# A change to a kernel

A Trainium2 kernel in raw Bass. Each change is traced through the code before it is run; then its result is given, and at the end why.

## The inputs

From the reference program:

~~~python
D_MODEL = 1024
BATCH = 1
SEQ = 512
DEPTH = 4
CHUNK = 64
N_META = 16
N_MIXERS = 3
N_POOL_LAYERS = (DEPTH + 2) // 3
N_DIFF_LAYERS = (DEPTH + 1) // 3
N_CONV_LAYERS = DEPTH // 3
POOL_WINDOWS = (2, 4, 8, 16)
POOL_GROUP = D_MODEL // len(POOL_WINDOWS)
DA_HEADS = 8
DA_HEAD_DIM = D_MODEL // (2 * DA_HEADS)
Q_BLOCK = 128
REL_BUCKETS = 32
REL_MAX_DIST = 128
CONV_WIDTH = 31
FFN_HIDDEN = ((8 * D_MODEL + 3 * 256 - 1) // (3 * 256)) * 256
RMS_EPS = 1e-6
LN_EPS = 1e-5
SUBLN_EPS = 1e-5
kernel_name = 'hybrid_pool_diffattn_conformer_trunk'
_drawn_inputs = setup_inputs
def setup_inputs(seed: int = 0) -> dict:
    key = jax.random.key(seed)
    ks = jax.random.split(key, 32)
    D, F = D_MODEL, FFN_HIDDEN
    return {
        'x': _normal(ks[0], (BATCH, SEQ, D), 1.0),
        'meta_tokens': _normal(ks[1], (N_META, D), 1.0),
        'norm_mix_g': 1.0 + _normal(ks[2], (DEPTH, D), 0.05),
        'norm_ffn_g': 1.0 + _normal(ks[3], (DEPTH, D), 0.05),
        'final_norm_g': 1.0 + _normal(ks[4], (D,), 0.05),
        'rel_bias_table': _normal(ks[5], (REL_BUCKETS, DA_HEADS), 0.5),
        'pool_w': _normal(ks[6], (N_POOL_LAYERS, len(POOL_WINDOWS), POOL_GROUP, POOL_GROUP), POOL_GROUP ** -0.5),
        'pool_b': _normal(ks[7], (N_POOL_LAYERS, D), 0.02),
        'pool_scale': 0.5 + _normal(ks[8], (N_POOL_LAYERS, D), 0.05),
        'attn_w_qkv': _normal(ks[9], (N_DIFF_LAYERS, D, 3 * D), D ** -0.5),
        'attn_w_o': _normal(ks[10], (N_DIFF_LAYERS, D, D), D ** -0.5),
        'attn_lambda_q1': _normal(ks[11], (N_DIFF_LAYERS, DA_HEAD_DIM), 0.1),
        'attn_lambda_k1': _normal(ks[12], (N_DIFF_LAYERS, DA_HEAD_DIM), 0.1),
        'attn_lambda_q2': _normal(ks[13], (N_DIFF_LAYERS, DA_HEAD_DIM), 0.1),
        'attn_lambda_k2': _normal(ks[14], (N_DIFF_LAYERS, DA_HEAD_DIM), 0.1),
        'attn_subln_g': 1.0 + _normal(ks[15], (N_DIFF_LAYERS, 2 * DA_HEAD_DIM), 0.05),
        'conv_w_in': _normal(ks[16], (N_CONV_LAYERS, D, 2 * D), D ** -0.5),
        'conv_b_in': _normal(ks[17], (N_CONV_LAYERS, 2 * D), 0.02),
        'conv_dw_w': _normal(ks[18], (N_CONV_LAYERS, CONV_WIDTH, D), CONV_WIDTH ** -0.5),
        'conv_dw_b': _normal(ks[19], (N_CONV_LAYERS, D), 0.02),
        'conv_ln_g': 1.0 + _normal(ks[20], (N_CONV_LAYERS, D), 0.05),
        'conv_ln_b': _normal(ks[21], (N_CONV_LAYERS, D), 0.02),
        'conv_w_out': _normal(ks[22], (N_CONV_LAYERS, D, D), D ** -0.5),
        'conv_b_out': _normal(ks[23], (N_CONV_LAYERS, D), 0.02),
        'ffn_w_gate': _normal(ks[24], (DEPTH, D, F), D ** -0.5),
        'ffn_w_up': _normal(ks[25], (DEPTH, D, F), D ** -0.5),
        'ffn_w_down': _normal(ks[26], (DEPTH, F, D), F ** -0.5),
    }
def setup_inputs(seed=0):
    import zlib
    import numpy as np
    out = dict(_drawn_inputs(seed))
    spreads = {}
    factors = {'conv_b_in': 6.062, 'conv_dw_b': 3.624, 'conv_ln_b': 6.416, 'conv_b_out': 4.35}
    for name, (base, spread) in spreads.items():
        noise = np.random.default_rng([zlib.crc32(name.encode()), seed]).standard_normal(out[name].shape)
        drawn = base * np.exp(spread * noise) if base else spread * noise
        out[name] = __import__('jax').numpy.asarray(drawn.astype(out[name].dtype))
    for name, factor in factors.items():
        out[name] = (out[name] * factor).astype(out[name].dtype)
    return out
~~~

## The kernel

This version passes the check below. Parts that the changes do not touch are left out, as marked.

~~~python
import itertools
import math
from contextlib import ExitStack
import numpy as np
import concourse.bass as bass
from concourse import mybir
F32 = mybir.dt.float32
F32R = mybir.dt.float32r
I32 = mybir.dt.int32
ALU = mybir.AluOpType
ACT = mybir.ActivationFunctionType
ds = bass.ds
P = 128
D = 1024
SEQ = 512
META = 16
TOK = META + SEQ
HALF = TOK // 2
NB = D // P
PAIRS = NB // 2
NF = 2816 // P
HEADS = 8
HEAD_DIM = 64
BUCKETS = 32
MAX_DIST = 128
# ... lines 26 to 46 left out
QT = SEQ // P
RMS_EPS, LN_EPS, SUBLN_EPS = 1e-6, 1e-5, 1e-5
LAM_INIT = 0.8 - 0.6 * math.exp(-0.3 * 1)
SLOT = 1024
# ... lines 51 to 60 left out
EARLY = HEADS - 2
LATE_TILES = 4
EARLY_BANKS = (0, 2, 0, 0, 2, 0, 2, 0)
LATE_BANKS = (4, 6, 2, 0, 4, 6, 4, 6)
STRIP = 32
STACK = 2 * STRIP + META
GROUPS = {5: (0, 6), HEADS - 1: (6, HEADS)}
MASKED = -1e30
LOWEST = -3e38
RSQRT_SEED = 0x5F3759DF
CUBIC = math.sqrt(0.375)
DVE_TILES = 2
# ... lines 73 to 80 left out
ROWS = 50
(R_POOL0, R_FFN0, R_ATTN, R_FFN1, R_CONV, R_LN, R_FFN2, R_POOL3, R_FFN3) = range(9)
SUMS_OF_ROWS = (R_POOL0,)
# ... lines 84 to 92 left out
        ratio = np.log(np.float32(n) / np.float32(exact)) / np.float32(math.log(MAX_DIST / exact))
# ... lines 94 to 105 left out
    cols, first = [], {}
    def phase(name, sizes):
        first[name] = len(cols)
# ... lines 109 to 136 left out
class Memory:
    def __init__(self, nc, ctx):
# ... lines 139 to 142 left out
        new = Placer(nc, base, end)
# ... lines 144 to 164 left out
        new = Placer(nc, keep, end)
# ... lines 166 to 176 left out
        new = Placer(nc, z_lo_at, z_lo_at + 4 * TILES * D)
        self.bands_raw = new("bands_raw", [P, 4, LOW0])
        new = Placer(nc, keep, z_lo_at)
        self.row_squares = new("row_squares", [P, TILES, D])
        new = Placer(nc, keep, end)
# ... lines 182 to 192 left out
        new = Placer(nc, keep + 4 * 4 * TOK, keep + 4 * 8 * TOK)
        self.x_low = new("x_low", [P, 4 * TOK])
        new = Placer(nc, keep + 4 * 12 * TOK, keep + 4 * 16 * TOK)
        self.x_high = new("x_high", [P, 4 * TOK])
        new = Placer(nc, t_at, t_lo_at)
        self.o_square = new("o_square", [P, NB * TOK])
        new = Placer(nc, mix_at, end)
        self.gate4 = new("gate4", [P, 4, HALF])
        self.up4 = new("up4", [P, 4, HALF])
        new = Placer(nc, keep, end)
        self.bias = new("bias", [P, HEADS * TOK])
        self.bias_cur = new("bias_cur", [P, TOK])
# ... lines 205 to 207 left out
        self.qk_hi = new("qk_hi", [P, 2, TOK], F32R)
        self.qk_lo = new("qk_lo", [P, 2, TOK], F32R)
        self.v_hi = new("v_hi", [P, 5, P], F32R)
        self.v_lo = new("v_lo", [P, QT, P], F32R)
        self.v_meta = new("v_meta", [P, P])
        self.vm_hi = new("vm_hi", [P, P], F32R)
        self.vm_lo = new("vm_lo", [P, P], F32R)
        self.wm_hi = new("wm_hi", [P, P], F32R)
        self.wm_lo = new("wm_lo", [P, P], F32R)
        self.bias_meta = new("bias_meta", [P, P])
        self.om_raw = new("om_raw", [P, P])
        self.om_work = new("om_work", [P, P])
        self.qkm_hi = self.w_hi[:, 2, EARLY * P:SLOT].rearrange("p (x n) -> p x n", x=2)
        self.qkm_lo = self.w_hi[:, 3, EARLY * P:SLOT].rearrange("p (x n) -> p x n", x=2)
# ... lines 222 to 224 left out
        self.scores = new("scores", [P, 2, TOK])
        self.weights0 = new("weights0", [P, TOK])
        self.weights1 = new("weights1", [P, TOK])
        self.weights_meta = new("weights_meta", [P, P])
        self.o_raw = new("o_raw", [P, TOK])
        self.o_sq = self.sumsq
        self.o_diag = self.square
        row_maxima = new("row_maxima", [P, 8])
        self.row_max, self.row_max1, self.neg_max = (row_maxima[:, 2 * n:2 * n + 2] for n in range(3))
# ... lines 234 to 239 stand in the diff
        self.o_v = new("o_v", [P, 5])
        self.o_hi = new("o_hi", [P, NB * TOK], F32R)
        self.o_lo = new("o_lo", [P, NB * TOK], F32R)
        new = Placer(nc, keep, end)
# ... lines 244 to 261 left out
        new = Placer(nc, conv_at, new.offset)
        self.tap_hi = new("tap_hi", [P, 2, LAST_TAPS + 2, GROUP], F32R)
        self.tap_lo = new("tap_lo", [P, 2, LAST_TAPS + 2, GROUP], F32R)
        new = Placer(nc, t_at, t_lo_at)
# ... lines 266 to 320 left out
        self.qkv_read = sem("qkv_read")
        self.qk_hi_ready = sem("qk_hi_ready")
        self.qk_ready = sem("qk_ready")
        self.scores_done = sem("scores_done")
        self.scores_read = sem("scores_read")
        self.exps_ready = sem("exps_ready")
        self.weights_ready = sem("weights_ready")
        self.turned = sem("turned")
        self.turned_hi = sem("turned_hi")
        self.turned_lo = sem("turned_lo")
        self.pv_done = sem("pv_done")
        self.o_copied = sem("o_copied")
# ... lines 333 to 340 left out
        self.qk_meta_copied = sem("qk_meta_copied")
        self.v_meta_copied = sem("v_meta_copied")
        self.om_hi_ready = sem("om_hi_ready")
        self.om_ready = sem("om_ready")
        self.part_added = sem("part_added")
# ... lines 346 to 385 left out
def wait(eng, sem, value):
    if not (isinstance(value, int) and value <= 0):
        eng.wait_ge(sem, value)
def pool_sums(r):
    return sum(x not in SUMS_OF_PAIRS + SUMS_OF_ROWS for x in range(r))
# ... lines 391 to 394 left out
def turn_number(h, what):
    if isinstance(h, int) and h == 1:
        return {"v": 0, "w01": 1, "w2": 2}[what]
    if isinstance(h, int) and h == HEADS + 1:
# ... lines 399 to 405 stand in the diff
    a, b = GROUPS[h]
    return slice(a * META, b * META)
def split_number(h, what):
    if isinstance(h, int) and h == 1:
        return {"v": 0, "w01": 1, "w2": 2}[what]
    return h * 4 + ({"w3": 0, "v": 1, "w01": 2, "w2": 3}[what] - 5)
# ... lines 412 to 415 left out
def score_parts(j):
    keys = META + (j + 1) * P if j < QT else META
    return [(0, 0, keys)] if keys <= 512 else [(0, 0, 512 - SPILL), (1, 512 - SPILL, keys)]
def trunk(nc, a, out):
    cols, first = plan()
    tiles = len(cols)
    ctx = ExitStack()
    with ctx:
# ... lines 424 to 427 left out
        ps = ctx.enter_context(nc.psum_tensor("ps", [P, 8, 512], F32))
# ... lines 429 to 433 left out
        def blk(t, d, t0=0, n=TOK):
# ... lines 435 to 730 left out
        def _(pe):
# ... lines 732 to 943 left out
            def ffn(layer, r, yn, hn, t0=0, half=HALF, pooled=None):
# ... lines 945 to 1039 left out
                def down_rows():
# ... lines 1041 to 1043 left out
                    def rows_of(i, b, k0, k1):
                        at, c = META + i * P, b * SEQ
                        bank = ps[:, 2 * i + b, :]
                        if k0 == 0:
                            for d in range(4):
                                col = (4 * b + d) * TOK + at
# ... lines 1050 to 1088 left out
            def project(h, par, c, k0, k1):
                head = isinstance(h, int) and h == 0
                tile0 = first["attn"]
                if k0 == 0:
# ... lines 1093 to 1098 left out
                    if c == 0 and not (isinstance(h, int) and h < 2):
                        pe.wait_ge(s.scores_read, tile_number(h - 2, QT - 1) + 1)
# ... lines 1101 to 1111 left out
            def score(h, par, j):
                wait(pe, s.scores_read, tile_number(h, j))
                q0 = META + j * P
                for part, k0, k1 in score_parts(j):
                    col = part * HALF
                    for n, (q, k) in enumerate(((m.qk_hi, m.qk_hi), (m.qk_lo, m.qk_hi), (m.qk_hi, m.qk_lo))):
                        for c in range(2):
                            rows = slice(c * HEAD_DIM, (c + 1) * HEAD_DIM)
                            mm = pe.matmul(ps[:, (4, proj_banks(par, 1))[part] + c, col:col + k1 - k0], q[rows, 0, q0:q0 + P],
                                           k[rows, 1, k0:k1], start=n == 0, stop=n == 2)
# ... lines 1122 to 1133 stand in the diff
                for n, j in enumerate(tiles_j):
                    w = (m.weights0, m.weights1)[j % 2]
                    pe.wait_ge(s.weights_ready, tile_number(h, j) + 1)
                    for i in range(j + 1):
                        col = (i * len(tiles_j) + n) * P
                        pe.transpose(ps[:, 7, col:col + P], w[:, META + i * P:META + (i + 1) * P], m.ident[:, :])
                    mm = pe.transpose(ps[:, 6, n * P:(n + 1) * P], w[:, 0:P], m.ident[:, :])
                return mm
            def weights_times_v(h):
# ... lines 1143 to 1149 left out
                if group_of(h):
                    cols = group_cols(h)
# ... lines 1152 to 1154 left out
            def o_sums(h):
                pe.wait_ge(s.o_squares, h + 1)
                for n in range(QT):
                    q0 = META + n * P
                    mm = pe.matmul(ps[:, 6, n:n + 1], m.o_sq[:, q0:q0 + P], m.ones[:, 0:1], start=True, stop=True)
                if group_of(h):
                    mm = pe.matmul(ps[:, 6, QT:QT + 1], m.om_work[:, :], m.ones[:, 0:1], start=True, stop=True)
                mm.then_inc(s.turned, 1)
            def spread_factors(h):
                pe.wait_ge(s.o_diagonal, h + 1)
                parts = ((0, DVE_TILES), (DVE_TILES, QT)) if isinstance(h, int) and h == HEADS - 1 else ((0, QT),)
                for n, (j0, j1) in enumerate(parts):
                    if n == 1:
                        pe.wait_ge(s.o_diag_rest, 1)
                    mm = pe.matmul(ps[:, 7, j0 * P:j1 * P], m.ones[:, :], m.o_diag[:, j0 * P:j1 * P], start=True, stop=True)
                if group_of(h):
                    cols = group_cols(h)
                    mm = pe.matmul(ps[:, 6, 0:cols.stop - cols.start], m.ones[:, :], m.om_work[:, cols], start=True, stop=True)
                mm.then_inc(s.turned, 1)
            def turn_v(h):
                for i in range(QT):
                    pe.transpose(ps[:, 7, i * P:(i + 1) * P], m.v[:, META + i * P:META + (i + 1) * P], m.ident[:, :])
                mm = pe.transpose(ps[:, 6, 0:P], m.v[:, 0:P], m.ident[:, :])
                if group_of(h):
                    pe.wait_ge(s.v_meta_copied, h + 1)
                    mm = pe.transpose(ps[:, 6, P:2 * P], m.v_meta[:, :], m.ident[:, :])
                mm.then_inc(s.turned, 1)
            def banks67_free(h, what):
                wait(pe, s.turned_lo, turn_number(h, what))
            def out_early(g, k):
                tile = first["attn_out"] + g
# ... lines 1186 to 1204 left out
            def some_early(n):
                for g, k in itertools.islice(early_blocks, n):
                    out_early(g, k)
            def out_late(g):
                tile = first["attn_out"] + NB + g // 2
                if g % 2 == 0:
                    pe.wait_ge(s.lo_ready, tile + 1)
                if g == 0:
                    pe.wait_ge(s.om_ready, 2)
                    pe.wait_ge(s.o_copied, HEADS)
                elif g == 1:
                    pe.wait_ge(s.o_normed, HEADS)
                elif g < 4:
                    pe.wait_ge(s.part_added, NB - 3 + g)
# ... lines 1219 to 1226 left out
            def turn_last_weights(h):
                banks67_free(h + 2, "w3")
                mm = turn_weights(h, (3,))
                if group_of(h):
                    pe.wait_ge(s.weights_ready, tile_number(h, QT) + 1)
                    mm = pe.transpose(ps[:, 6, P:2 * P], m.weights_meta[:, :], m.ident[:, :])
# ... lines 1233 to 1251 stand in the diff
                if old:
                    if mid:
                        pe.wait_ge(s.scores_read, tile_number(h1, 0) + 1)
                    pe.wait_ge(s.turned_lo, turn_number(h, "w3") + 1)
                    weights_times_v(h2)
                if mid:
# ... lines 1258 to 1304 stand in the diff
                banks67_free(HEADS + 1, "sums")
                o_sums(h2)
# ... lines 1307 to 1313 stand in the diff
            for i, n in enumerate(TILE_ROWS):
                pe.wait_ge(x_in[i], 32 if i == 0 else 16)
                if i >= 3:
# ... lines 1317 to 1330 left out
            attention_step(1, 1, True, True, False)
            with pe.Fori(1, HEADS // 2 - 1) as i:
                for par in range(2):
# ... lines 1334 to 1340 stand in the diff
            def fill(n):
                for _ in range(n):
                    pe.matmul(ps[:, 0, 0:HALF], m.y_hi[:, 0:P], m.y_hi[:, 0:HALF], start=True, stop=True)
# ... lines 1344 to 1370 left out
        def _(act):
# ... lines 1372 to 1450 left out
            def ffn(layer, hn, yn, row, t0=0, n=TOK):
# ... lines 1452 to 1515 left out
                def part(i, j):
# ... lines 1517 to 1553 left out
                rounds(f"down{layer}", NB, 1, 2, lambda d: y_hi(d, hn, yn, row, 0, TOK),
                       given={2: [(pool3 - 4, 512), (pool3 - 3, 512)], 3: [(pool3 - 2, 512), (pool3 - 1, 512)]}
# ... lines 1556 to 1568 stand in the diff
                n, last = j1 + 1 - j0, j1 + 1
                keys = min(j1 + 1, QT - 1)
                act.activation(m.wt_hi[:, 0:keys, j0 * P:(j1 + 1) * P],
# ... lines 1572 to 1580 left out
                e.then_inc(s.turned_hi, 1)
            def copy_rows(h):
                act.wait_ge(s.pv_done, h + 1)
                wait(act, s.o_lo_ready, h)
                wait(act, s.o_guessed, h)
# ... lines 1586 to 1599 left out
            def om_hi(h):
                act.wait_ge(s.o_normed, h + 1)
                act.activation(meta_blocks(m.o_hi, h), m.om_raw[:, group_cols(h)].rearrange("p (h t) -> p h t", t=META),
                               ACT.Copy).then_inc(s.om_hi_ready, 1)
# ... lines 1604 to 1609 left out
            def o_hi(h):
                act.wait_ge(s.o_normed, h + 1)
                act.activation(blk(m.o_hi, h, META, SEQ), m.o_raw[:, META:], ACT.Copy).then_inc(s.o_hi_ready, 1)
            def attention_step(h, proj, mid, old):
                h1, h2 = h - 1, h - 2
                t0 = first["attn"]
                if not (isinstance(h, int) and h <= 2):
# ... lines 1617 to 1622 stand in the diff
                    split_hi(first["attn_out"] + 2, 0, 0, EARLY * P)
                if mid:
                    exponentials(h1, 0)
# ... lines 1626 to 1630 left out
                if mid:
                    act.wait_ge(s.turned, turn_number(h, "v") + 1)
# ... lines 1633 to 1637 left out
                    e.then_inc(s.turned_hi, 1)
                if proj:
                    split_hi(t0 + 3, h, 4, 512)
# ... lines 1641 to 1652 stand in the diff
                    split_hi(first["attn_out"] + 4, 0, 0, EARLY * P)
                if mid:
                    exponentials(h1, 2)
# ... lines 1656 to 1659 left out
                elif mid:
                    split_hi(first["attn_out"] + 5, 0, 0, EARLY * P)
                if mid:
# ... lines 1663 to 1680 stand in the diff
                    om_hi(h2)
                    o_hi(h2)
# ... lines 1683 to 1685 left out
            for i, n in enumerate(TILE_ROWS):
                act.wait_ge(x_in[i], 32 if i == 0 else 16)
                e = act.activation(m.row_squares[0:n, i, :], m.x_rows[0:n, i, :], ACT.Square,
                                   accum_out=m.tok_x[0:n, i:i + 1])
# ... lines 1690 to 1694 left out
            act.activation(m.lam_s[:, 2:4], m.lam_s[:, 0:2], ACT.Exp).then_inc(s.lam_exps, 1)
# ... lines 1696 to 1721 left out
            def conv_gate(c):
# ... lines 1723 to 1727 left out
                for tap in range(tensor_taps(c)):
                    for dst, w in ((m.tap_hi, m.vec_hi), (m.tap_lo, m.vec_lo)):
                        e = act.activation(dst[:, par, LAST_TAPS - tap, :], m.diag[:, :], ACT.Copy,
                                           scale=w[:, ds(c * ROWS + (ROW_DW + tap), 1)].bitcast(F32))
# ... lines 1732 to 1760 left out
            for c in range(NB):
                act.wait_ge(s.cv_scaled, c + 1)
                act.activation(blk(m.cv, c), blk(m.cv, c), ACT.Silu, scale=vec_col(ROW_LNG, c),
                               bias=vec_col(ROW_LNB, c)).then_inc(s.cv_silu_ready, 1)
# ... lines 1765 to 1773 left out
            for i in range(QT):
                for b in range(2):
                    act.wait_ge(s.rows_done, 2 * i + b + 1)
                    act.activation(m.out_squares[:, b * SEQ:(b + 1) * SEQ], ps[:, 2 * i + b, :], ACT.Square,
                                   accum_out=m.row_parts[:, 2 * i + b:2 * i + b + 1]).then_inc(s.row_summed, 1)
# ... lines 1779 to 1783 left out
        def _(dve):
            def split_lo(t, i, per, n):
                if n == 0:
                    return
                slot = t % SLOTS
                dve.wait_ge(s.hi_ready, i * per + (t + 1))
                dve.tensor_tensor(m.w_lo[:, slot, 0:n], m.w_raw[:, slot, 0:n],
                                  m.w_hi[:, slot, 0:n].bitcast(F32), ALU.subtract).then_inc(s.lo_ready, 1)
# ... lines 1792 to 1934 left out
            def ffn(layer, r, yn, row, t0=0, half=HALF):
# ... lines 1936 to 2068 left out
                def part(i, j):
# ... lines 2070 to 2102 left out
                if layer == 3:
                    for c in range(SLOTS, LAST_F):
                        at = slice((c - SLOTS) * SLOT, (c - SLOTS + 1) * SLOT)
                        dve.wait_ge(s.hi_ready, down0 + c + 1)
                        dve.tensor_tensor(m.y_lo[:, at], m.w_raw[:, (down0 + c) % SLOTS, :], m.y_hi[:, at].bitcast(F32),
                                          ALU.subtract).then_inc(s.lo_ready, 1)
# ... lines 2109 to 2113 left out
                out_rounds(f"down{layer}", 1, 2, half, t0, None, yn, row, (0, 2, 4, 6),
                           given={2: [(pool3 - 4, 512), (pool3 - 3, 512)], 3: [(pool3 - 2, 512)]},
                           before_low=lambda: split_lo(pool3 + 3, 0, 0, 512))
# ... lines 2117 to 2161 stand in the diff
            def weights_lo(h, what, j0, j1, group=None):
                dve.wait_ge(s.turned_hi, split_number(h, what) + 1)
                n, last = j1 + 1 - j0, j1 + 1
                keys = min(j1 + 1, QT - 1)
# ... lines 2166 to 2175 left out
                dve.tensor_tensor(m.wtm[STRIP:STRIP + META, j0:last, :],
                                  ps[0:META, 6, 0:(last - j0) * P].rearrange("p (j e) -> p j e", e=P),
                                  m.wtm[0:META, j0:last, :].bitcast(F32), ALU.subtract).then_inc(s.turned_lo, 1)
            def guess_factors(h, step):
                dve.wait_ge(s.turned, turn_number(step, "sums") + 1)
# ... lines 2181 to 2193 left out
            def norm_rows(h, step):
                dve.wait_ge(s.turned, turn_number(step, "o") + 1)
                if group_of(h):
                    at = group_cols(h)
                    dve.scalar_tensor_tensor(out=m.om_raw[:, at], in0=ps[:, 6, 0:at.stop - at.start],
                                             scalar=m.sub_gain[:, 0:1], in1=m.om_raw[:, at], op0=ALU.mult, op1=ALU.mult)
                dve.scalar_tensor_tensor(out=m.o_raw[:, META:], in0=ps[:, 7, :], scalar=m.sub_gain[:, 0:1],
                                         in1=m.o_raw[:, META:], op0=ALU.mult, op1=ALU.mult).then_inc(s.turned_lo, 1)
                dve.drain().then_inc(s.o_normed, 1)
            def o_lo(h):
                dve.wait_ge(s.o_hi_ready, h + 1)
                dve.tensor_tensor(blk(m.o_lo, h, META, SEQ), m.o_raw[:, META:], blk(m.o_hi, h, META, SEQ).bitcast(F32),
                                  ALU.subtract).then_inc(s.o_lo_ready, 1)
            def om_lo(h):
                a, b = GROUPS[h]
                hi, lo = (t[:, :].rearrange("p (h t) -> p h t", h=HEADS)[:, a:b, 0:META] for t in (m.o_hi, m.o_lo))
                dve.wait_ge(s.om_hi_ready, sum(g <= h for g in GROUPS))
                dve.tensor_tensor(lo, m.om_raw[:, group_cols(h)].rearrange("p (h t) -> p h t", t=META), hi.bitcast(F32),
                                  ALU.subtract).then_inc(s.om_ready, 1)
            def add_early(g):
                dve.wait_ge(s.tile_used, first["attn_out"] + g + 1)
                hd = halves(blk(m.h, g))
                dve.tensor_tensor(hd, banks(EARLY_BANKS[g], HALF), hd, ALU.add).then_inc(s.part_added, 1)
            def add_late(g):
                if g % 2 == 0:
                    dve.wait_ge(s.late_done, g // 2 + 1)
                else:
                    dve.wait_ge(s.tile_used, first["attn_out"] + NB + g // 2 + 1)
                hd = halves(blk(m.h, g))
                dve.tensor_tensor(hd, banks(LATE_BANKS[g], HALF), hd, ALU.add).then_inc(s.h_ready, 1)
            def read_projection(h, par, c, x, scale):
                dve.wait_ge(s.tile_used, h * 4 + (first["attn"] + (1, 2, 4)[c]))
# ... lines 2226 to 2319 stand in the diff
                at = TILE_STARTS[i] + seen
                for b in range(2):
                    e = dve.tensor_copy(m.h[:, 4 * b * TOK:4 * (b + 1) * TOK].rearrange("p (d t) -> p d t", d=4)[:, :, at:at + n - seen],
# ... lines 2323 to 2331 left out
                              by_block[:, ROW_POOL_S:ROW_POOL_S + 2, :], ALU.mult).then_inc(s.vec_bias_ready, 1)
            pool_layer("pool0", 0, R_POOL0, Y_FFN0, H_POOL0, ROW_FFN + 0)
            dve.wait_ge(s.lam_exps, 1)
# ... lines 2335 to 2351 stand in the diff
                    y_lo(d - 1, Y_FFN1, ROW_FFN + 1, 0, TOK)
                if d in (2, 4):
# ... lines 2354 to 2361 left out
            def add_products(c, par):
# ... lines 2363 to 2369 left out
                dve.tensor_tensor(odd, odd, m.cv_swap[:, :], ALU.add).then_inc(s.cv_ready, 1)
            def conv_block(c):
# ... lines 2372 to 2384 left out
                sums = (blk(m.cv, c), m.cv_odd[:, :])
# ... lines 2386 to 2468 left out
~~~

## The check

Each version is built for the chip and then run in the instruction-level simulator with its race detector on. The run must end, and the outputs must be finite and agree with the reference within bounds. A version can fail by a data race, a semaphore race, a deadlock, NaN or inf, wrong values, a read of memory that it has not written, or a refusal by the build. The simulator fills memory that was never written with NaN and refuses most reads of bytes that still belong to an earlier tile.

## Change 1, to the kernel above

~~~diff
--- before.py
+++ after.py
@@ -234,6 +234,9 @@
         row_sums = new("row_sums", [P, 16])
         self.row_sum, self.row_eps = row_sums[:, 0:10], row_sums[:, 10:15]
         self.row_ratio = row_maxima[:, 6:7]
+        meta_maxima = new("meta_maxima", [P, 8])
+        self.meta_max, self.neg_meta_max = (meta_maxima[:, 2 * n:2 * n + 2] for n in range(2))
+        self.meta_scores = self.scores[:, :, META + 3 * P:META + 3 * P + 6 * META]
         self.o_x = new("o_x", [P, 5])
         self.o_r = new("o_r", [P, 5])
         self.o_t = new("o_t", [P, 5])
@@ -399,7 +402,10 @@
         return 6 * h - 9 + {"w3": 0, "sums": 1, "o": 2}[what]
     return h * 6 + ({"w3": 0, "v": 1, "sums": 2, "w01": 3, "o": 4, "w2": 5}[what] - 9)
 def tile_number(h, j):
-    return h * QT + (j + sum(isinstance(h, int) and g < h for g in GROUPS))
+    if isinstance(h, int):
+        order = (0, 1, QT, 2, 3) if h in GROUPS else (0, 1, 2, 3)
+        return h * QT + sum(g < h for g in GROUPS) + order.index(j)
+    return h * QT + j
 def group_of(h):
     return GROUPS.get(h) if isinstance(h, int) else None
 def group_cols(h):
@@ -1122,12 +1128,11 @@
                 mm.then_inc(s.scores_done, 1)
             def score_meta(h):
                 cols = group_cols(h)
-                pe.wait_ge(s.scores_read, tile_number(h, QT))
                 pe.wait_ge(s.qk_meta_copied, h + 1)
                 for n, (q, k) in enumerate(((m.qkm_hi, m.qkm_hi), (m.qkm_lo, m.qkm_hi), (m.qkm_hi, m.qkm_lo))):
                     for c in range(2):
                         rows = slice(c * HEAD_DIM, (c + 1) * HEAD_DIM)
-                        mm = pe.matmul(ps[:, 4 + c, 0:cols.stop - cols.start], q[rows, 0, :], k[rows, 1, cols],
+                        mm = pe.matmul(ps[:, 4 + c, META + 3 * P:META + 3 * P + cols.stop - cols.start], q[rows, 0, :], k[rows, 1, cols],
                                        start=n == 0, stop=n == 2)
                 mm.then_inc(s.scores_done, 1)
             def turn_weights(h, tiles_j):
@@ -1233,19 +1238,16 @@
                 mm.then_inc(s.turned, 1)
             def attention_step(h, par, proj, mid, old):
                 h1, h2 = h - 1, h - 2
-                last = isinstance(h, int) and h == HEADS
-                def fill(c, k0, k1, blocks):
+                def fill(c, k0, k1):
                     if proj:
                         project(h, par, c, k0, k1)
-                    elif last:
-                        some_early(blocks)
-                fill(0, 0, 4, 5)
+                fill(0, 0, 4)
                 if old:
                     turn_last_weights(h2)
                 if mid:
                     pe.wait_ge(s.qk_ready, h1 * 2 + 2)
                     score(h1, par, 0)
-                fill(0, 4, 8, 5)
+                fill(0, 4, 8)
                 if proj and isinstance(h, int) and h == 0:
                     pe.wait_ge(s.h_ready, NB * (H_FFN0 + 1))
                     sum_tokens(R_ATTN)
@@ -1258,47 +1260,77 @@
                     pe.wait_ge(s.qkv_read, h1 * 3 + 3)
                     banks67_free(h, "v")
                     turn_v(h1)
-                fill(1, 0, 2, 2)
+                fill(1, 0, 2)
                 if mid:
                     if old:
                         pe.wait_ge(s.o_copied, h2 + 1)
                     score(h1, par, 1)
-                fill(1, 2, 4, 2)
+                    if group_of(h1):
+                        score_meta(h1)
+                fill(1, 2, 4)
                 if old:
                     banks67_free(h, "sums")
                     o_sums(h2)
-                fill(1, 4, 6, 2)
+                fill(1, 4, 6)
                 if mid:
                     score(h1, par, 2)
-                fill(1, 6, 8, 2)
+                fill(1, 6, 8)
                 if proj and isinstance(h, int) and h == 0:
                     spread_rstd(R_ATTN)
                 if mid:
                     banks67_free(h, "w01")
                     turn_weights(h1, (0, 1)).then_inc(s.turned, 1)
-                fill(2, 0, 2, 2)
+                fill(2, 0, 2)
                 if mid:
-                    if proj:
-                        pe.wait_ge(s.qkv_read, h * 3 + 2)
-                    else:
-                        pe.wait_ge(s.part_added, 2)
+                    pe.wait_ge(s.qkv_read, h * 3 + 2)
                     score(h1, par, 3)
-                fill(2, 2, 5, 3)
+                fill(2, 2, 5)
                 if old:
                     banks67_free(h, "o")
                     spread_factors(h2)
-                if mid and group_of(h1):
-                    score_meta(h1)
-                fill(2, 5, 8, 3)
+                fill(2, 5, 8)
                 if mid:
                     banks67_free(h, "w2")
                     turn_weights(h1, (2,)).then_inc(s.turned, 1)
-                if last:
-                    some_early(2)
+            def attention_last_scores():
+                h, h1, h2 = HEADS, HEADS - 1, HEADS - 2
+                turn_last_weights(h2)
+                some_early(5)
+                pe.wait_ge(s.qk_ready, h1 * 2 + 2)
+                score(h1, 0, 0)
+                some_early(1)
+                pe.wait_ge(s.scores_read, tile_number(h1, 0) + 1)
+                pe.wait_ge(s.turned_lo, turn_number(h, "w3") + 1)
+                weights_times_v(h2)
+                pe.wait_ge(s.qkv_read, h1 * 3 + 3)
+                banks67_free(h, "v")
+                turn_v(h1)
+                some_early(2)
+                pe.wait_ge(s.o_copied, h2 + 1)
+                score(h1, 0, 1)
+                score_meta(h1)
+                some_early(2)
+                banks67_free(h, "sums")
+                o_sums(h2)
+                some_early(2)
+                score(h1, 0, 2)
+                some_early(2)
+                banks67_free(h, "w01")
+                turn_weights(h1, (0, 1)).then_inc(s.turned, 1)
+                some_early(4)
+                pe.wait_ge(s.part_added, 2)
+                score(h1, 0, 3)
+                some_early(2)
+                banks67_free(h, "o")
+                spread_factors(h2)
+                some_early(4)
+                banks67_free(h, "w2")
+                turn_weights(h1, (2,)).then_inc(s.turned, 1)
+                some_early(3)
             def attention_end():
                 h2 = HEADS - 1
                 turn_last_weights(h2)
-                some_early(4)
+                some_early(3)
                 pe.wait_ge(s.turned_lo, turn_number(HEADS + 1, "w3") + 1)
                 weights_times_v(h2)
                 some_early(3)
@@ -1307,7 +1339,7 @@
                 some_early(5)
                 banks67_free(HEADS + 1, "o")
                 spread_factors(h2)
-                some_early(8)
+                some_early(10)
                 for g in range(NB):
                     out_late(g)
             pe.wait_ge(s.consts_ready, 1)
@@ -1334,7 +1366,7 @@
                     attention_step(i * 2 + par, par, True, True, True)
             for h in (HEADS - 2, HEADS - 1):
                 attention_step(h, h % 2, True, True, True)
-            attention_step(HEADS, 0, False, True, True)
+            attention_last_scores()
             attention_end()
             ffn(1, R_FFN1, Y_FFN1, H_ATTN)
             pair_layer("conv_in", NB, 2 * HEAD_F, R_CONV, Y_CONV, H_FFN1, 0, HALF, conv=True)
@@ -1556,13 +1588,15 @@
                        if layer == 2 else None)
             def exponentials(h, j):
                 rows, keys = slice(0, P), META + (j + 1) * P
+                scores, neg_max = m.scores, m.neg_max
                 if j == QT:
                     rows = group_cols(h)
                     keys = rows.stop - rows.start
+                    scores, neg_max = m.meta_scores, m.neg_meta_max
                 act.wait_ge(s.scores_read, tile_number(h, j) + 1)
                 for c in range(2):
-                    e = act.activation(m.scores[rows, c, 0:keys], m.scores[rows, c, 0:keys], ACT.Exp,
-                                       bias=m.neg_max[rows, c:c + 1], accum_out=m.row_sum[rows, 5 * c + j:5 * c + j + 1])
+                    e = act.activation(scores[rows, c, 0:keys], scores[rows, c, 0:keys], ACT.Exp,
+                                       bias=neg_max[rows, c:c + 1], accum_out=m.row_sum[rows, 5 * c + j:5 * c + j + 1])
                 e.then_inc(s.exps_ready, 1)
             def weights_hi(h, what, j0, j1, group=None):
                 act.wait_ge(s.turned, turn_number(h, what) + 1)
@@ -1617,6 +1651,13 @@
                     o_hi(h - 3)
                 if old:
                     weights_hi(h, "w3", 3, 3, h2 if group_of(h2) else None)
+                if mid:
+                    act.wait_ge(s.qk_ready, h1 * 2 + 2)
+                    act.activation(m.qkm_hi[:, :, ds(h1 * META, META)], m.qk_hi[:, :, 0:META], ACT.Copy)
+                    act.activation(m.qkm_lo[:, :, ds(h1 * META, META)], m.qk_lo[:, :, 0:META], ACT.Copy)\
+                       .then_inc(s.qk_meta_copied, 1)
+                    act.wait_ge(s.qkv_read, h1 * 3 + 3)
+                    act.activation(m.v_meta[:, ds(h1 * META, META)], m.v[:, 0:META], ACT.Copy).then_inc(s.v_meta_copied, 1)
                 if proj:
                     split_hi(t0 + 2, h, 4, 512)
                 elif mid:
@@ -1641,12 +1682,9 @@
                 elif mid:
                     split_hi(first["attn_out"] + 3, 0, 0, EARLY * P)
                 if mid:
-                    act.wait_ge(s.qk_ready, h1 * 2 + 2)
-                    act.activation(m.qkm_hi[:, :, ds(h1 * META, META)], m.qk_hi[:, :, 0:META], ACT.Copy)
-                    act.activation(m.qkm_lo[:, :, ds(h1 * META, META)], m.qk_lo[:, :, 0:META], ACT.Copy)\
-                       .then_inc(s.qk_meta_copied, 1)
-                if mid:
                     exponentials(h1, 1)
+                    if group_of(h1):
+                        exponentials(h1, QT)
                 if proj:
                     split_hi(t0 + 4, h, 4, SLOT)
                 elif mid:
@@ -1663,18 +1701,14 @@
                     exponentials(h1, 3)
                 if group_of(h2) and mid:
                     om_hi(h2)
+                if mid:
+                    weights_hi(h, "w2", 2, 2)
                 if proj:
-                    wait(act, s.scores_done, tile_number(h1, QT - 1) + 1)
+                    if not (isinstance(h, int) and h == 0):
+                        act.wait_ge(s.scores_done, tile_number(h1, QT - 1) + 1)
                     for c, x in enumerate((m.q, m.k)):
                         act.wait_ge(s.qkv_read, h * 3 + (c + 1))
                         act.activation(m.qk_hi[:, c, :], x[:, :], ACT.Copy).then_inc(s.qk_hi_ready, 1)
-                if mid:
-                    weights_hi(h, "w2", 2, 2)
-                    if group_of(h1):
-                        exponentials(h1, QT)
-                if proj:
-                    act.wait_ge(s.qkv_read, h * 3 + 3)
-                    act.activation(m.v_meta[:, ds(h * META, META)], m.v[:, 0:META], ACT.Copy).then_inc(s.v_meta_copied, 1)
                 if old and not mid:
                     split_hi(first["attn_out"] + NB, 0, 0, 512)
                     rest_of_diagonal()
@@ -2117,45 +2151,49 @@
             def row_maxima(h, par, j):
                 rows = slice(0, P)
                 col = BIAS0 - META - j * P
-                parts = score_parts(j)
-                bias = m.bias_cur
-                if j == QT:
-                    rows = group_cols(h)
-                    col, bias = rows.start, m.bias_meta
-                    parts = [(0, 0, rows.stop - rows.start)]
                 dve.drain()
-                dve.wait_ge(s.scores_done, tile_number(h, j) + 1)
+                dve.wait_ge(s.scores_done, tile_number(h, QT if j == 1 and group_of(h) else j) + 1)
                 if j == 0:
                     dve.wait_ge(s.bias_cur_ready, h + 1)
                 dve.memset(m.tok_t[:, 7:8], 0.0)
-                for part, k0, k1 in parts:
+                for part, k0, k1 in score_parts(j):
                     top = (m.row_max, m.row_max1)[part]
                     for c in range(2):
                         bank = (4, proj_banks(par, 1))[part] + c
                         dve.tensor_tensor_reduce(out=m.scores[rows, c, k0:k1],
                                                  in0=ps[rows, bank, part * HALF:part * HALF + k1 - k0],
-                                                 in1=bias[rows, col + k0:col + k1], scale=1.0,
+                                                 in1=m.bias_cur[rows, col + k0:col + k1], scale=1.0,
                                                  scalar=m.row_max[rows, c:c + 1] if part else LOWEST,
                                                  op0=ALU.add, op1=ALU.max, accum_out=top[rows, c:c + 1])
                     dve.drain()
                 dve.tensor_scalar(m.neg_max[rows, :], top[rows, :], -1.0, None, ALU.mult)\
                    .then_inc(s.scores_read, 1)
+            def meta_maxima(h):
+                rows = group_cols(h)
+                n = rows.stop - rows.start
+                for c in range(2):
+                    dve.tensor_tensor_reduce(out=m.meta_scores[rows, c, 0:n], in0=ps[rows, 4 + c, META + 3 * P:META + 3 * P + n],
+                                             in1=m.bias_meta[rows, rows], scale=1.0, scalar=LOWEST, op0=ALU.add, op1=ALU.max,
+                                             accum_out=m.meta_max[rows, c:c + 1])
+                dve.drain()
+                dve.tensor_scalar(m.neg_meta_max[rows, :], m.meta_max[rows, :], -1.0, None, ALU.mult)\
+                   .then_inc(s.scores_read, 1)
             def combine(h, j):
                 rows, keys = slice(0, P), slice(0, META + (j + 1) * P)
-                w, w_keys = (m.weights0, m.weights1)[j % 2], keys
+                w, w_keys, scores = (m.weights0, m.weights1)[j % 2], keys, m.scores
                 if j == QT:
                     rows = w_keys = group_cols(h)
-                    w, keys = m.weights_meta, slice(0, rows.stop - rows.start)
+                    w, keys, scores = m.weights_meta, slice(0, rows.stop - rows.start), m.meta_scores
                 dve.wait_ge(s.exps_ready, tile_number(h, j) + 1)
                 dve.reciprocal(m.row_ratio[rows, :], m.row_sum[rows, 5 + j:6 + j])
                 dve.drain()
                 dve.tensor_scalar(m.row_ratio[rows, :], m.row_ratio[rows, :], m.row_sum[rows, j:j + 1],
                                   m.neg_lam[rows, 0:1], ALU.mult, ALU.mult)
                 dve.drain()
-                dve.scalar_tensor_tensor(out=w[rows, w_keys], in0=m.scores[rows, 1, keys],
-                                         scalar=m.row_ratio[rows, 0:1], in1=m.scores[rows, 0, keys],
+                dve.scalar_tensor_tensor(out=w[rows, w_keys], in0=scores[rows, 1, keys],
+                                         scalar=m.row_ratio[rows, 0:1], in1=scores[rows, 0, keys],
                                          op0=ALU.mult, op1=ALU.add).then_inc(s.weights_ready, 1)
-                if j == (QT if group_of(h) else QT - 1):
+                if j == QT - 1:
                     wait(dve, s.o_guessed, h)
                     dve.scalar_tensor_tensor(out=m.row_eps[:, :], in0=m.row_sum[:, 0:5], scalar=SUBLN_EPS,
                                              in1=m.row_sum[:, 0:5], op0=ALU.mult, op1=ALU.mult)
@@ -2226,94 +2264,113 @@
                 dve.scalar_tensor_tensor(out=halves(x[:, :]), in0=banks(proj_banks(par, c), HALF), scalar=scale,
                                          in1=halves(m.rstd[:, :]), op0=ALU.mult, op1=ALU.mult)\
                    .then_inc(s.qkv_read, 1)
-            def attention_step(h, par, proj, mid, old):
+            def v_lo(h, h1):
+                dve.wait_ge(s.turned_hi, split_number(h, "v") + 1)
+                dve.tensor_tensor(m.v_lo[:, :, :], ps[:, 7, :].rearrange("p (j e) -> p j e", j=QT),
+                                  m.v_hi[:, 1:, :].bitcast(F32), ALU.subtract)
+                if group_of(h1):
+                    dve.tensor_tensor(m.vm_lo[:, :], ps[:, 6, P:2 * P], m.vm_hi[:, :].bitcast(F32), ALU.subtract)
+                dve.tensor_tensor(m.v_hi[2 * STRIP:STACK, 0, :], ps[0:META, 6, 0:P],
+                                  m.v_hi[0:META, 0, :].bitcast(F32), ALU.subtract).then_inc(s.turned_lo, 1)
+            def attention_step(h, par, mid, old):
                 h1, h2 = h - 1, h - 2
                 t0 = first["attn"]
-                if not (isinstance(h, int) and h <= 2):
-                    o_lo(h - 3)
                 if old:
                     weights_lo(h, "w3", 3, 3, h2 if group_of(h2) else None)
                 if mid:
                     row_maxima(h1, par, 0)
-                if proj:
-                    split_lo(t0 + 2, h, 4, 512)
-                elif mid:
-                    split_lo(first["attn_out"] + 2, 0, 0, EARLY * P)
+                    split_lo(t0 + 1, h, 4, SLOT)
+                if not (isinstance(h, int) and h <= 2):
+                    o_lo(h - 3)
+                split_lo(t0 + 2, h, 4, 512)
                 if mid:
                     combine(h1, 0)
-                if proj:
-                    if isinstance(h, int) and h == 0:
-                        rstd_of(R_ATTN, RMS_EPS)
-                    dve.drain()
-                    read_projection(h, par, 0, m.q, HEAD_DIM ** -0.5)
+                if isinstance(h, int) and h == 0:
+                    rstd_of(R_ATTN, RMS_EPS)
+                dve.drain()
+                read_projection(h, par, 0, m.q, HEAD_DIM ** -0.5)
                 if mid:
-                    dve.wait_ge(s.turned_hi, split_number(h, "v") + 1)
-                    dve.tensor_tensor(m.v_lo[:, :, :], ps[:, 7, :].rearrange("p (j e) -> p j e", j=QT),
-                                      m.v_hi[:, 1:, :].bitcast(F32), ALU.subtract)
+                    v_lo(h, h1)
+                    row_maxima(h1, par, 1)
                     if group_of(h1):
-                        dve.tensor_tensor(m.vm_lo[:, :], ps[:, 6, P:2 * P], m.vm_hi[:, :].bitcast(F32), ALU.subtract)
-                    dve.tensor_tensor(m.v_hi[2 * STRIP:STACK, 0, :], ps[0:META, 6, 0:P],
-                                      m.v_hi[0:META, 0, :].bitcast(F32), ALU.subtract).then_inc(s.turned_lo, 1)
-                    row_maxima(h1, par, 1)
-                if proj:
-                    split_lo(t0 + 3, h, 4, 512)
-                elif mid:
-                    split_lo(first["attn_out"] + 3, 0, 0, EARLY * P)
-                    add_early(0)
-                    add_early(1)
-                elif old:
-                    for c in (6, 7):
-                        split_lo(first["attn_out"] + c, 0, 0, EARLY * P)
-                    add_early(4)
+                        meta_maxima(h1)
+                split_lo(t0 + 3, h, 4, 512)
                 if old:
                     guess_factors(h2, h)
                 if mid:
                     combine(h1, 1)
+                    if group_of(h1):
+                        combine(h1, QT)
                     row_maxima(h1, par, 2)
-                if proj:
-                    split_lo(t0 + 4, h, 4, SLOT)
-                    read_projection(h, par, 1, m.k, 1.0)
-                elif mid:
-                    add_early(2)
-                    split_lo(first["attn_out"] + 4, 0, 0, EARLY * P)
+                split_lo(t0 + 4, h, 4, SLOT)
+                read_projection(h, par, 1, m.k, 1.0)
                 if mid:
+                    dve.wait_ge(s.turned, turn_number(h, "w01") + 1)
+                    combine(h1, 2)
                     weights_lo(h, "w01", 0, 1)
-                    combine(h1, 2)
                     row_maxima(h1, par, 3)
-                if old and mid:
+                if old:
                     norm_rows(h2, h)
                 if mid:
                     combine(h1, 3)
-                if mid and group_of(h1):
-                    row_maxima(h1, par, QT)
-                if proj:
-                    read_projection(h, par, 2, m.v, 1.0)
-                    for c, x in enumerate((m.q, m.k)):
-                        dve.wait_ge(s.qk_hi_ready, h * 2 + (c + 1))
-                        dve.tensor_tensor(m.qk_lo[:, c, :], x[:, :], m.qk_hi[:, c, :].bitcast(F32), ALU.subtract)\
-                           .then_inc(s.qk_ready, 1)
+                if old and group_of(h2):
+                    om_lo(h2)
                 if mid:
                     weights_lo(h, "w2", 2, 2)
-                if mid and group_of(h1):
-                    combine(h1, QT)
-                if mid and group_of(h2):
-                    om_lo(h2)
-                if proj:
-                    split_lo(t0 + 5, h, 4, SLOT)
-                elif mid:
-                    split_lo(first["attn_out"] + 5, 0, 0, EARLY * P)
-                    add_early(3)
-                if old and not mid:
-                    add_early(5)
-                    split_lo(first["attn_out"] + NB, 0, 0, 512)
-                    norm_rows(h2, h)
-                    add_early(6)
-                    om_lo(h2)
-                    o_lo(h2)
-                    split_lo(first["attn_out"] + NB + 1, 0, 0, 512)
-                    add_early(7)
-                    for c in range(2, LATE_TILES):
-                        split_lo(first["attn_out"] + NB + c, 0, 0, 512)
+                for c, x in enumerate((m.q, m.k)):
+                    dve.wait_ge(s.qk_hi_ready, h * 2 + (c + 1))
+                    dve.tensor_tensor(m.qk_lo[:, c, :], x[:, :], m.qk_hi[:, c, :].bitcast(F32), ALU.subtract)\
+                       .then_inc(s.qk_ready, 1)
+                read_projection(h, par, 2, m.v, 1.0)
+            def attention_last_scores():
+                h, h1, h2 = HEADS, HEADS - 1, HEADS - 2
+                out0 = first["attn_out"]
+                weights_lo(h, "w3", 3, 3)
+                row_maxima(h1, 0, 0)
+                split_lo(out0 + 1, 0, 0, EARLY * P)
+                o_lo(h - 3)
+                combine(h1, 0)
+                split_lo(out0 + 2, 0, 0, EARLY * P)
+                add_early(0)
+                v_lo(h, h1)
+                row_maxima(h1, 0, 1)
+                meta_maxima(h1)
+                guess_factors(h2, h)
+                combine(h1, 1)
+                combine(h1, QT)
+                add_early(1)
+                row_maxima(h1, 0, 2)
+                split_lo(out0 + 3, 0, 0, EARLY * P)
+                dve.wait_ge(s.turned, turn_number(h, "w01") + 1)
+                combine(h1, 2)
+                weights_lo(h, "w01", 0, 1)
+                add_early(2)
+                row_maxima(h1, 0, 3)
+                norm_rows(h2, h)
+                split_lo(out0 + 4, 0, 0, EARLY * P)
+                combine(h1, 3)
+                weights_lo(h, "w2", 2, 2)
+                add_early(3)
+                split_lo(out0 + 5, 0, 0, EARLY * P)
+            def attention_end():
+                h, h2 = HEADS + 1, HEADS - 1
+                out0 = first["attn_out"]
+                o_lo(h - 3)
+                weights_lo(h, "w3", 3, 3, h2)
+                for c in (6, 7):
+                    split_lo(out0 + c, 0, 0, EARLY * P)
+                add_early(4)
+                guess_factors(h2, h)
+                add_early(5)
+                split_lo(out0 + NB, 0, 0, 512)
+                norm_rows(h2, h)
+                om_lo(h2)
+                o_lo(h2)
+                add_early(6)
+                split_lo(out0 + NB + 1, 0, 0, 512)
+                add_early(7)
+                for c in range(2, LATE_TILES):
+                    split_lo(out0 + NB + c, 0, 0, 512)
             for i, n in enumerate(TILE_ROWS):
                 dve.wait_ge(s.rows_turned, i + 1)
                 seen = CUT - OVER if i == 2 else 0
@@ -2335,17 +2392,17 @@
             dve.scalar_tensor_tensor(out=m.neg_lam[:, :], in0=m.lam_s[:, 3:4], scalar=-LAM_INIT,
                                      in1=m.lam_s[:, 2:3], op0=ALU.add, op1=ALU.subtract)
             ffn(0, R_FFN0, Y_ATTN, ROW_MIX + 1)
-            attention_step(0, 0, True, False, False)
-            attention_step(1, 1, True, True, False)
+            attention_step(0, 0, False, False)
+            attention_step(1, 1, True, False)
             for h in (2, 3):
-                attention_step(h, h % 2, True, True, True)
+                attention_step(h, h % 2, True, True)
             with dve.Fori(2, HEADS // 2 - 1) as i:
                 for par in range(2):
-                    attention_step(i * 2 + par, par, True, True, True)
+                    attention_step(i * 2 + par, par, True, True)
             for h in (HEADS - 2, HEADS - 1):
-                attention_step(h, h % 2, True, True, True)
-            attention_step(HEADS, 0, False, True, True)
-            attention_step(HEADS + 1, 1, False, False, True)
+                attention_step(h, h % 2, True, True)
+            attention_last_scores()
+            attention_end()
             for d in range(NB):
                 add_late(d)
                 if d > 0:
~~~

### Trace

1. Hunks in diff order.
- Memory gains `meta_maxima` [P,8], 32 bytes per partition, and `meta_scores`, a view of `scores` columns 400 to 495.
- `tile_number` orders a grouped head as 0, 1, QT, 2, 3.
- `score_meta` drops its `scores_read` wait and writes banks 4 and 5 from column 400.
- PE: the meta scores follow score 1. Step 8 becomes `attention_last_scores`, and the `some_early` counts change.
- ACT: meta exponentials use the new views. The qkm and `v_meta` copies move to the start of the step after their head. `w2` comes before `qk_hi`.
- DVE: `meta_maxima`, `v_lo` and two end functions are new. k's low split, `o_lo`, `combine(2)`, `om_lo` and v's `read_projection` move.

2. Numbering. Group heads are 5 and 7. Head 5 has tiles 20, 21, 22 (meta), 23, 24. Head 6 starts at 25. Head 7 has 29, 30, 31 (meta), 32, 33. The loop `Fori(1, 3)` on PE reaches scored heads up to 4, and `Fori(2, 3)` on DVE scores 3 and 4. A symbolic head therefore gets `h * QT + j` with no group below it, which is right. PE increments `scores_done` for score 0, score 1, meta, 2, 3. DVE's `scores_read`, ACT's `exps_ready` and the combines follow the same order.

3. Can meta scores overwrite live PSUM? Score 1 writes columns 0 to 271; meta for head 5 writes 400 to 495, and for head 7 writes 400 to 431, all inside 512 columns. Score 0 waited for every tile of the previous head, and score 1 waited for tile 0 to be read and, through `o_copied`, for ACT's copy of the previous head's product with v out of bank 4, so columns from 400 are dead. `start=True` clears has_written bits over the whole bank, as the Trainium skill's PSUM page says, but only bits, and score 1's group has stopped by then. Data survives.

4. Can DVE read bank 4 while PE writes meta? `row_maxima(h, 1)` waits `tile_number(h, QT) + 1`: 23 for head 5, so both score 1 and meta are complete. Score 2 waits `scores_read` 23, which counts meta's maxima. The bank is owned by one engine at each point.

5. SBUF `scores`. Row maxima 1 and 2 write below column 400, beside meta at 400 to 495. Row maxima 3 writes through 527, but `combine(h1, QT)` comes earlier on DVE and `row_maxima` opens with a drain. Meta has its own `neg_meta_max`, so ACT's bias for tile 1 is not overwritten. `meta_maxima` drains between its reduction and its negation. Every row ACT reads has been written.

6. `combine(1)` is now followed directly by `combine(QT)`, and both use `row_ratio`. The second's reciprocal writes it after the first's final read, a write after a read on the strict-FIFO Vector queue. The reads of the new value have drains before them. Nothing stale is consumed.

7. qkm copies. `score_meta(5)` reads all 128 q columns, while ACT writes head 6's columns in step 7. That copy waits `qk_ready` 14, which needs `qk_hi_ready` for head 6, which ACT gave after `scores_done` 25, past the meta matmuls. Ordered. Within step h, the copy precedes ACT's new `qk_hi`, and DVE writes `qk_lo` only after that.

8. `v_meta` is now copied a step later. Could DVE replace `m.v` first? DVE reaches `read_projection(h, par, 2, ...)` only after `qk_hi_ready`, and ACT issues those increments after its `v_meta` copy. `turn_v` of a group waits `v_meta_copied`, given early in the ACT step. The write is held.

9. k's low split. The old `t0+5` in step h is `t0 + 1` with the next h, so the order of tiles stays consecutive. Step 0 has no mid and needs no such split; step 1 splits `t0+5`. PE needs it first at `fill(1, 0, 2)`, after score 0, and DVE needs only score 0 before it. At step 8 it becomes `out0+1` with 768 columns, enough for six heads. No wait cycle appears.

10. Weights buffers. `combine(2)` writes `weights0`, which PE transposes for tile 0. The new `dve.wait_ge(s.turned, turn_number(h, "w01") + 1)` closes this, and covers `weights1` for `combine(3)`. PE reaches w01 after score 2 and needs the sums turn's release (v's in step 1), which `guess_factors` gave (`v_lo` in step 1), and `weights_ready` for tiles 0 and 1, which `combine(0)` and `combine(1)` gave. `turned_lo` keeps w3, v, sums, w01, o, w2.

11. ACT's w2 before `qk_hi`: PE turns tile 2 after v's projection and does not need this head's q and k splits. DVE's `weights_lo` w2 precedes its `qk_hi_ready` waits, matching ACT. `om_lo(5)` in step 7 has `om_hi(5)` before w2 on ACT. No engine waits backwards.

12. Last scores. `some_early` sums 5+1+2+2+2+2+4+2+4+3 = 27; the old step had 28. The end changes 4 to 3 and 8 to 10, so the total is kept. Taking six blocks per g, g0 ends at 6, before `add_early(0)` is needed for `v_lo`. Block 6 needs head 5's `o_lo`, which DVE issues after score 0. g1 ends at 12, before score 2, and `add_early(1)` precedes row maxima 2. g2 ends at 18; `part_added` 2 is already reachable for score 3. g3 ends at 24 and uses `add_early(2)`, issued before row maxima 3. In the end function g4 ends at 30, g5 at 36, inside the five blocks before `spread_factors`, so `add_early(5)` before `norm_rows` cannot block it. g6 and g7 finish in the final ten.

13. g4 reuses bank 2 after score 3's spill. Its wait stands in `out_early`, whose lines are left out. Its count is not judged.

14. Row sums: `row_eps` is computed at tile 3, after the meta sum in column 4, since tile 3's exponentials are last. `row_eps` of the previous head was consumed by `guess_factors` earlier. The `bias_meta` read follows the same `bias_cur_ready` wait, made at j = 0. The 32 added bytes are small.

15. Weighing: no printed place fails. The riskiest new access is meta scores sharing banks 4 and 5 with score 1, closed by the `row_maxima` wait on tile QT and score 2's wait on `scores_read`. Remaining doubt lies in unseen waits that use the renumbered tiles. The forecast is a pass.

Verdict before the run: it passes the check (chance of passing: 77 in 100).

### Result

The version failed with a data race.

~~~text
RaceCondition: Single-core race (core 0)
WRITE(row_maxima_117) without proper synchronization with prior op READ(row_maxima_117) which is DVE instruction #739, but this WRITE is only synchronized with DVE instructions through #738.
Prior Instruction I-17220 : DVE TensorScalarPtr out=[dt.float32@weights1_114_set:[[528, 128], [1, 272]]] in=[dt.float32@scores_112_set+528:[[1056, 128], [1, 272]], dt.float32@row_maxima_117_set+6:[[8, 128], [1, 1]], dt.float32@scores_112_set:[[1056, 128], [1, 272]]] op0=AluOpType.mult reverse0=False op1=AluOpType.add reverse1=False apply_transpose=False is_tensor_scalar_addr=False is_scalar_tensor_tensor=True is_tensor_tensor_scan=False negate_second_output=False  update:S[weights_ready]++1
Current Instruction I-17222 : DVE Reciprocal wait:S[exps_ready]>=23 out=[dt.float32@row_maxima_117_set+6:[[8, 96], [1, 1]]] in=[dt.float32@row_sums_118_set+9:[[16, 96], [1, 1]]] 
~~~

## Trying a fix

The earlier op, DVE #739, is the closing `scalar_tensor_tensor` of `combine(h1, 1)`: 272 keys, output `weights1`, scalar `row_maxima` column 6, which is `row_ratio`. The later op is the `reciprocal` of `combine(h1, QT)` on 96 rows, so head 5, waiting `exps_ready` 23; it rewrites that column. Synchronization reaches only #738. Step 6 saw this pair but wrongly took queue order for completion. The added `combine(h1, QT)` directly after `combine(h1, 1)` set it off; between other combines, the drain opening `row_maxima` separates them. `attention_last_scores` repeats the pair for head 7. The repair must complete the read before the overwrite, or remove the overwrite. A drain in the `j == QT` branch of `combine` covers both calls; a second ratio column would need new storage.

~~~diff
--- before.py
+++ after.py
@@ -2185,4 +2185,5 @@
                     rows = w_keys = group_cols(h)
                     w, keys, scores = m.weights_meta, slice(0, rows.stop - rows.start), m.meta_scores
+                    dve.drain()
                 dve.wait_ge(s.exps_ready, tile_number(h, j) + 1)
                 dve.reciprocal(m.row_ratio[rows, :], m.row_sum[rows, 5 + j:6 + j])
~~~

The drain makes the `row_ratio` read of tile 1 finish before the meta reciprocal writes it, for head 5 and head 7. It adds no semaphore count and no space, and it waits only for earlier Vector work, so it cannot form a wait cycle. The other printed combines already have a drain between them. The remaining risk is a second fault later in head 5, or in the last scores, whose left-out `out_early` waits cannot be recounted. A pass is likely. Chance of passing: 80 in 100.

The patched version passed the check.

The pass confirms that draining before tile QT's `reciprocal` cures the reported race; the patched version was not run on a chip. The meta scores keep their early place. "A second ratio column would need new storage" is false: in `meta_maxima`, [P, 8], the two views take columns 0 to 3, so columns 4 to 7 are free.

## Why change 1 failed

The detector does not take the Vector queue's order as ordering a write after an earlier read; a drain, or a wait that implies completion, is needed. Before the change `row_maxima(h1, par, QT)` opened with that drain, ahead of `combine(h1, QT)`. The run does not show what a chip would do here; what the Trainium skill's VectorE page measures is a stale read after a write on the same engine.

The trace in hindsight. Step 6 went wrong. It named the pair and closed it as "a write after a read on the strict-FIFO Vector queue". FIFO concerns order in the queue; without a wait or an explicit drain between the two, it does not show the earlier read complete before the later write.

The printed code gave the sign: `row_maxima` opens with a bare `dve.drain()` before every other tile's `combine`, while the new `meta_maxima` opens with none and runs before `combine(h1, 1)`, not between the two calls. The drains inside `combine` order its own steps, not its final read against the next call.

Step 15 then concluded "no printed place fails", which is false because of this pair, and named a PSUM access as the riskiest. Recounting the tile numbers (20 to 24, 29 to 33) and the early blocks (27 against 28, total kept) finds them right.

To carry over. When two calls to a helper with a fixed scratch operand follow each other on the Vector engine, look for a drain, or a wait that implies that the first call's last read has completed, between that read and the first write of the next call. Vector queue order does not satisfy this race detector for such a pair.
